# A change to a kernel

A Trainium2 kernel in raw Bass. Each change is traced through the code before it is run; then its result is given, and at the end why.

## The inputs

From the reference program:

~~~python
D_MODEL = 2048
BATCH = 1
SEQ = 512
DEPTH = 1
CHUNK = 64
D_MIX = D_MODEL
N_ATTN_HEADS = 16
HEAD_DIM = 64
D_ATTN = N_ATTN_HEADS * HEAD_DIM
D_RNN = D_MIX - D_ATTN
N_RNN_BLOCKS = 16
RNN_BLOCK = D_RNN // N_RNN_BLOCKS
RNN_CONV_W = 4
RG_C = 8.0
D_FF = 3 * D_MODEL
FFN_CONV_W = 3
Q_BLOCK = 128
EPS = 1e-6
D_IN = 3 * D_ATTN + N_ATTN_HEADS + 2 * D_RNN
SPLITS = (D_ATTN, 2 * D_ATTN, 3 * D_ATTN, 3 * D_ATTN + N_ATTN_HEADS, 3 * D_ATTN + N_ATTN_HEADS + D_RNN)
kernel_name = "fox_rglru_hymba_sandwich_block"
_drawn_inputs = setup_inputs
def setup_inputs(seed: int = 0) -> dict:
    key = jax.random.key(seed)
    ks = jax.random.split(key, 24)
    f32 = jnp.float32
    nrm = lambda k, shape, s: jax.random.normal(k, shape, f32) * s
    gain = lambda k, shape: 1.0 + 0.02 * jax.random.normal(k, shape, f32)
    L = DEPTH
    u = jax.random.uniform(ks[10], (L, D_RNN), f32, 0.9, 0.999)
    a0 = u ** (1.0 / RG_C)
    rg_lambda = jnp.log(a0) - jnp.log1p(-a0)
    return {
        "x": jax.random.normal(ks[0], (BATCH, SEQ, D_MODEL), f32),
        "norm_mix_pre": gain(ks[1], (L, D_MODEL)),
        "w_in": nrm(ks[2], (L, D_MODEL, D_IN), D_MODEL ** -0.5),
        "b_forget": 2.0 + 0.5 * jax.random.normal(ks[3], (L, N_ATTN_HEADS), f32),
        "conv_rnn_w": nrm(ks[4], (L, RNN_CONV_W, D_RNN), RNN_CONV_W ** -0.5),
        "conv_rnn_b": nrm(ks[5], (L, D_RNN), 0.01),
        "w_rg_a": nrm(ks[6], (L, N_RNN_BLOCKS, RNN_BLOCK, RNN_BLOCK), RNN_BLOCK ** -0.5),
        "b_rg_a": nrm(ks[7], (L, D_RNN), 0.01),
        "w_rg_x": nrm(ks[8], (L, N_RNN_BLOCKS, RNN_BLOCK, RNN_BLOCK), RNN_BLOCK ** -0.5),
        "b_rg_x": nrm(ks[9], (L, D_RNN), 0.01),
        "rg_lambda": rg_lambda,
        "norm_attn_out": gain(ks[11], (L, D_ATTN)),
        "norm_rnn_out": gain(ks[12], (L, D_RNN)),
        "w_out": nrm(ks[13], (L, D_MIX, D_MODEL), D_MIX ** -0.5),
        "norm_mix_post": gain(ks[14], (L, D_MODEL)),
        "norm_ffn_pre": gain(ks[15], (L, D_MODEL)),
        "w_gate": nrm(ks[16], (L, D_MODEL, D_FF), D_MODEL ** -0.5),
        "w_up": nrm(ks[17], (L, D_MODEL, D_FF), D_MODEL ** -0.5),
        "conv_ffn_w": nrm(ks[18], (L, FFN_CONV_W, D_FF), FFN_CONV_W ** -0.5),
        "conv_ffn_b": nrm(ks[19], (L, D_FF), 0.01),
        "w_down": nrm(ks[20], (L, D_FF, D_MODEL), D_FF ** -0.5),
        "norm_ffn_post": gain(ks[21], (L, D_MODEL)),
    }
def setup_inputs(seed=0):
    import zlib
    import numpy as np
    out = dict(_drawn_inputs(seed))
    spreads = {}
    factors = {'b_rg_a': 26.838,
     'b_rg_x': 8.0,
     'norm_attn_out': 16.333,
     'norm_rnn_out': 17.232,
     'norm_mix_post': 3.389,
     'norm_ffn_pre': 3.309,
     'conv_ffn_b': 22.862,
     'norm_ffn_post': 16.402}
    for name, (base, spread) in spreads.items():
        noise = np.random.default_rng([zlib.crc32(name.encode()), seed]).standard_normal(out[name].shape)
        drawn = base * np.exp(spread * noise) if base else spread * noise
        out[name] = __import__('jax').numpy.asarray(drawn.astype(out[name].dtype))
    for name, factor in factors.items():
        out[name] = (out[name] * factor).astype(out[name].dtype)
    return out
~~~

## The kernel

This version passes the check below. Parts that the changes do not touch are left out, as marked.

~~~python
from contextlib import ExitStack
import concourse.bass as bass
from concourse import mybir
F32 = mybir.dt.float32
F32R = mybir.dt.float32r
ALU = mybir.AluOpType
ACT = mybir.ActivationFunctionType
AXX = mybir.AxisListType.X
P = 128
S = 512
D = 2048
KT = D // P
# ... lines 13 to 18 left out
QT = S // P
UK = 8
UW = UK * P
# ... lines 22 to 25 left out
U_MIX = 2
U_OUT = U_MIX + PER_PAIR * NP
U_FF = U_OUT + 2 * KT
# ... lines 29 to 31 left out
U_FAST = U_FF + 4 * PLAIN
U_HID = U_FAST + 7 * NS
HS = S // 2
GROUPS = 4
PER_GROUP = FT // 2
NU = U_DOWN + GROUPS * PER_GROUP
N_OUT, N_FF, N_FAST, N_HID = U_OUT - U_MIX, U_FF - U_MIX, U_FAST - U_MIX, U_HID - U_MIX
CH = 3
CK = UK
PAIRS_OUT = KT // 2
ND = CH * PAIRS_OUT
# ... lines 43 to 51 stand in the diff
           ((0, 2), (1, 7), (2, 8), (5, 11), (3, 13), (4, 15), (6, 17)))
SQUARES_BY_ROUND = (0, 0, 0, 2, 5, 8, 10, 12, 14)
# ... lines 54 to 63 left out
MORE = (32, 64)
# ... lines 65 to 86 left out
AFTER_Y = 2 * KT
OPEN = 8
EARLY = 2
X1_STEPS = tuple((k, h) for h in range(2) for k in range(3)) + tuple((k, 2) for k in range(3, KT))
T_ORDER = (0, 1, 4, 5, 6, 7, 2, 3)
LINE = 64
LOG1P = [1.0 / n for n in (15, 13, 11, 9, 7, 5, 3)]
def word(t):
    return t.bitcast(F32)
def at_least(eng, sem, value):
    if isinstance(value, int) and value <= 0:
        return
    eng.wait_ge(sem, value)
# ... lines 100 to 112 left out
def block_kernel(nc, xT, par_d, weights, gate_w, out):
# ... lines 114 to 117 left out
    with ExitStack() as ctx:
        def sb_in(stack, name, shape, dt=F32):
            return stack.enter_context(nc.sbuf_tensor(name, [P, *shape], dt))
        def sb(name, shape, dt=F32):
            return sb_in(ctx, name, shape, dt)
        def sem(name):
            return ctx.enter_context(nc.semaphore(name))
# ... lines 125 to 127 left out
        cols = sb("cols", [2, QT])
        sb("four_cols", [QT])
        raw = sb("raw", [2, UW])
        ones = sb("ones", [P])
        rms = sb("rms", [S])
        sq = sb("sq", [2, S])
        std = sq[:, 1]
        acc = sb("acc", [S])
        ident = sb("ident", [P])
        even_odd = w_all[:, 0:4 * UW + 4 * LINE // 4].rearrange("p (b x) -> p b x", b=2)
        w_hi, w_lo = [[even_odd[:, :, S * c:S * c + S].rearrange("p b (a n) -> p a b n", n=P) for c in (2 + part, part)]
                      for part in range(2)]
        banks = [ctx.enter_context(nc.psum_tensor(f"bank{i}", [P, S], F32)) for i in range(8)]
        PJ, SB, PT = banks[0:2], banks[2:5], banks[5:8]
# ... lines 142 to 148 stand in the diff
        plain.close()
        act_hi = sb("act_hi", [KT, S], F32R)
# ... lines 151 to 195 left out
        start.close()
# ... lines 197 to 203 stand in the diff
        rms_b = sb_in(outp, "rms_b", [S])
        o1 = sb_in(outp, "o1", [S])
        o2 = sb_in(outp, "o2", [S])
        outp.close()
# ... lines 208 to 217 left out
        raw_s24 = sb_in(ffn, "raw_s24", [UW])
        pv = sb_in(ffn, "pv", [HS])
# ... lines 220 to 230 left out
        pu = sb_in(ffn, "pu", [HS])
        ffn.close()
        names = """par_landed hi_done split_done unit_used consts_set zeros_set
# ... lines 234 to 240 left out
            res_landed og_scaled x1_done x1_stored x1sq_done x1sum_ready
            gate_taken tap_done conv_done gelu_done h_done x1_gained t_formed t_hi_done t_split
            a11_landed a12_landed a22_landed s3_half s3_landed s2_done s4_done
            p1_copied pu_done pw_done c22_done c11_taken c12_done c21_done
            diag_done spread_done
# ... lines 246 to 252 stand in the diff
         wf_landed, wf_hi_done, wf_split, f_done, f_low_done, f_taken, f_ready, f_exp,
# ... lines 254 to 264 left out
         p1_copied, pu_done, pw_done, c22_done, c11_taken, c12_done, c21_done,
         diag_done, spread_done,
# ... lines 267 to 273 stand in the diff
        raw_landed = [sem(f"raw_landed{s}") for s in range(2)]
# ... lines 275 to 290 left out
        def col(name, i=0):
            c = COLS[name] + i
            return par[:, c:c + 1] if isinstance(c, int) else par[:, bass.ds(c, 1)]
        def tile_of(t, i, part=slice(0, P)):
# ... lines 295 to 301 left out
        def k_tiles(t):
            return t.rearrange("p (a b n) -> p a b n", b=2, n=P)
        def early(m, part):
            return k_tiles(w_early[:, m, part])
        def x1_cols(h):
            return slice(0, S) if h == 2 else slice(HS * h, HS * h + HS)
# ... lines 308 to 316 left out
        P00, P01, P10, P11 = [act_quadrant(r, n) for r in range(2) for n in range(2)]
        T0, T1, T2, T3 = [t_slot(t) for t in range(4)]
# ... lines 319 to 326 left out
            return last + 7 if c == CH - 1 and n == 6 else last + n
# ... lines 328 to 337 stand in the diff
            c, o = (i - NS) // PAIRS_OUT, (i - NS) % PAIRS_OUT
            u, n = U_DOWN + o // 2 * PER_GROUP + CK * c, o % 2 * 2 * P + r * P
            return weights[u:u + CK].rearrange("u p (t n) -> t p u n", t=2)[kh][:, :, n:n + P]
        def q_place(m):
            return (p1[:], pu[:]) if m < 2 else (sq[:, 0, 0:HS], sq[:, 0, HS:S])
# ... lines 343 to 348 left out
        def _(sp):
# ... lines 350 to 353 left out
            def opening_unit(m):
# ... lines 355 to 357 left out
                four = raw[:, m % 2].rearrange("p (i n) -> p i n", i=4)
# ... lines 359 to 383 left out
            with sp.Fori(1, NP) as p:
                for i, w in enumerate(PAIR_ORDER):
                    sp.wait_ge(split_done, p * PER_PAIR + (i - 1))
                    sp.dma_start(raw[:, i % 2], weights[bass.ds(p * PER_PAIR + (U_MIX + w), 1)].rearrange(
                        "a p n -> p (a n)")).then_inc(raw_landed[i % 2], 16)
            for c, parts in enumerate(OUT_PARTS):
                sp.wait_ge(split_done, N_OUT + c - 1)
                two = raw[:, c % 2].rearrange("p (t n) -> p t n", t=2)
                for half, k0, k1, at in parts:
                    src = weights[U_OUT:U_OUT + 4].rearrange("(t h) p n -> h p t n", h=2)[half]
                    sp.dma_start(two[:, :, P * at:P * (at + k1 - k0)], src[:, :, P * k0:P * k1]).then_inc(
                        raw_landed[c % 2], 16)
            def whole_units(t0, t1):
                with sp.Fori(t0, t1) as t:
                    for s in range(2):
# ... lines 399 to 417 stand in the diff
                    sp.wait_ge(split_done, splits(i, n))
# ... lines 419 to 422 left out
            for i in range(NF):
# ... lines 424 to 430 left out
                if i < NS:
                    sp.dma_start(raw_s1[:, i % 2], weights[u + 2]).then_inc(s1_half[i % 2], 16)
# ... lines 433 to 454 left out
                else:
                    sp.wait_ge(split_done, N_FAST)
                if i < NS:
                    sp.dma_start(raw[:, 1], weights[u + 1]).then_inc(a12_landed, 16)
                else:
                    sp.dma_start(in_k(raw[:, 1]), down_weights(i, 0, 1)).then_inc(a12_landed, 16)
# ... lines 461 to 464 left out
                if i < NS:
                    sp.dma_start(raw_a22[:], weights[u + 3]).then_inc(a22_landed, 16)
                else:
                    sp.dma_start(in_k(raw_a22[:]), down_weights(i, 1, 1)).then_inc(a22_landed, 16)
            for t in range(KT):
# ... lines 470 to 483 stand in the diff
            def load_gates(p):
# ... lines 485 to 489 left out
            pool.memset(ones[:], 1.0).then_inc(consts_set, 1)
            pool.memset(ident[:], 0.0).then_inc(zeros_set, 1)
            pool.memset(mask[:], 0.0).then_inc(zeros_set, 1)
            pool.memset(xr[:, 0:4], 0.0).then_inc(zeros_set, 1)
            pool.memset(acc[:], 0.0).then_inc(zeros_set, 1)
# ... lines 495 to 602 left out
            for i in range(NF):
# ... lines 604 to 626 left out
                    add_to_s1(i + 2)
# ... lines 628 to 636 stand in the diff
                act.wait_ge(raw_landed[s], (u - s) * 8 + (16 + more[s]))
                at_least(act, unit_used, u - 1)
                act.activation(w_hi[s], k_tiles(raw[:, s]), ACT.Copy).then_inc(hi_done, 1)
            def root(n, bank, dst, width=D):
                act.wait_ge(sum_done, n)
                act.activation(dst, bank[:], ACT.Sqrt, scale=1.0 / width, bias=eps[:, 0:1]).then_inc(std_done, 1)
            def pt_his(n, e):
                for b, (c, w) in enumerate(T_BANKS):
                    act.wait_ge(pt_done, n * 3 + (b + 1))
                    act.activation(pt_hi[e][:, c:c + w], HEAD_BANKS[e][b][:, 0:w], ACT.Copy).then_inc(pt_hi_done, 1)
# ... lines 647 to 838 left out
            act.wait_ge(raw_landed[0], (N_OUT + 6) * 8 + 16 + MORE[0])
            act.wait_ge(unit_used, N_OUT + 4)
            act.activation(w_hi[0], k_tiles(raw[:, 0]), ACT.Copy).then_inc(hi_done, 1)
            root(2, PT[1], rms_a[:], DA)
            root(3, PT[2], rms_b[:], DA)
            def out_square(t):
                act.wait_ge(o_done, t + 1)
                act.activation(sq[:, 0], o1[:], ACT.Square).then_inc(osq_done, 1)
            split(N_OUT + 7, 1)
            split(N_OUT + 8, 0)
            out_square(0)
            out_square(1)
            split(N_OUT + 9, 1)
            out_square(2)
# ... lines 853 to 879 stand in the diff
                act.activation(sq[:, 0, x1_cols(h)], o1[:, x1_cols(h)], ACT.Square).then_inc(osq_done, 1)
            def half_root(h, sums):
                q = slice(2 * h, 2 * h + 2)
                act.wait_ge(sum_done, 4 + h)
                act.activation(cols[:, 0, q], sums[:, 0:2], ACT.Sqrt, scale=1.0 / D, bias=eps[:, 0:1]).then_inc(std_done, 1)
# ... lines 885 to 891 stand in the diff
                act.wait_ge(x1_done, step + 1)
                act.activation(act_hi[:, k, c], x1[:, k, c], ACT.Copy, scale=col("g_ffn", k)).then_inc(act_hi_done, 1)
            def x1_whole(k):
                act.activation(og[:, k], x1[:, k], ACT.Square).then_inc(x1sq_done, 1)
                act.dma_start(out[:, k], x1[:, k]).then_inc(x1_stored, 16)
            last_square(0)
            half_root(0, SB[2])
            x1_hi(0)
            x1_hi(1)
# ... lines 901 to 907 stand in the diff
                x1_whole(k)
# ... lines 909 to 918 left out
            def gain_x1(i):
                k = T_ORDER[i]
                act.wait_ge(act_split, AFTER_Y + k + KT // 2 + 4)
# ... lines 922 to 1016 left out
            for i in range(NF):
# ... lines 1018 to 1040 left out
                if NS <= i < NS + 2 * PAIRS_OUT:
# ... lines 1042 to 1050 left out
                    act.activation(Y_STAGE[n % 2][0][:, 0:HS], banks[2 + 3 * (i % 2)][:, 0:HS], ACT.Copy).then_inc(
                        c11_taken, 1)
                hi(i + 1, 0)
                hi(i + 1, 1)
# ... lines 1055 to 1069 stand in the diff
            def split(u, s):
                dve.wait_ge(hi_done, u + 1)
                dve.tensor_tensor(w_lo[s], k_tiles(raw[:, s]), word(w_hi[s]), ALU.subtract).then_inc(split_done, 1)
            def lo_of_scaled(k, src, gain, n):
                dve.wait_ge(act_hi_done, n + 1)
                dve.scalar_tensor_tensor(out=tile_of(act_lo, k), in0=tile_of(src, k), scalar=col(gain, k),
                                         in1=word(tile_of(act_hi, k)), op0=ALU.mult,
                                         op1=ALU.subtract).then_inc(act_split, 1)
            def invert_root(n, dst, src, inverted):
                dve.wait_ge(std_done, n)
                dve.reciprocal(dst, src).then_inc(rms_set, 1)
                dve.wait_ge(rms_set, inverted)
            def invert_half(h):
                q, shape = slice(2 * h, 2 * h + 2), [P, QT // 2, P]
# ... lines 1084 to 1137 left out
            def logits(n, e, p, i0, i1):
# ... lines 1139 to 1145 left out
                for i, (qt, b, bc, c) in list(enumerate(S_SEGS))[i0:i1]:
# ... lines 1147 to 1155 left out
                    diag = sm[:, c + w - P:c + w]
# ... lines 1157 to 1404 left out
            def out_tile(t, s, after_taken=None):
                first, second = OUT_BANKS[s]
                if isinstance(t, int) and t == 0:
                    dve.wait_ge(unit_used, N_OUT + 5)
                else:
                    dve.wait_ge(unit_used, t * 2 + (N_OUT + 2))
                chain(dve.tensor_tensor(o1[:], first[:], rms_a[:], ALU.mult))
                dve.tensor_tensor(o2[:], second[:], rms_b[:], ALU.mult).then_inc(wo_taken, 1)
                if after_taken:
                    after_taken()
                dve.wait_ge(wo_taken, t + 1)
                dve.tensor_tensor(o1[:], o1[:], o2[:], ALU.add).then_inc(o_done, 1)
                dve.wait_ge(o_done, t + 1)
                dve.tensor_scalar(tile_of(og, t), o1[:], col("g_post", t), None, ALU.mult)
                dve.wait_ge(osq_done, t + 1)
                ins = dve.tensor_tensor(acc[:], acc[:], sq[:, 0], ALU.add)
                if isinstance(t, int) and t == KT - 2:
                    ins.then_inc(osum_ready, 1)
                    dve.wait_ge(osum_ready, 1)
                else:
                    chain(ins)
# ... lines 1426 to 1447 left out
            with dve.Fori(1, 3) as i:
                chain.loop(i - 1, 8)
                for m in range(4):
                    split(i * 8 + (N_OUT + 2 * m + 3), 1)
                    out_tile(i * 4 + m, m)
# ... lines 1453 to 1477 stand in the diff
                dve.wait_ge(og_scaled, step + 1)
                dve.tensor_tensor(x1[:, k, c], x1[:, k, c], og[:, k, c], ALU.add).then_inc(x1_done, 1)
            def x1_lo(step):
                k, h = X1_STEPS[step]
                c = x1_cols(h)
                dve.wait_ge(act_hi_done, 2 * KT + step + 1)
                dve.scalar_tensor_tensor(out=act_lo[:, k, c], in0=x1[:, k, c], scalar=col("g_ffn", k),
                                         in1=word(act_hi[:, k, c]), op0=ALU.mult, op1=ALU.subtract).then_inc(act_split, 1)
            dve.wait_ge(last_h0_made, 1)
# ... lines 1487 to 1493 left out
            dve.wait_ge(spread_done, 1)
# ... lines 1495 to 1503 left out
            x1_lo(2)
            invert_half(1)
            dve.wait_ge(spread_done, 2)
# ... lines 1507 to 1525 stand in the diff
                dve.wait_ge(unit_used, used)
                at_least(dve, conv_done, j)
# ... lines 1528 to 1698 left out
            def first_of_b(i):
# ... lines 1700 to 1707 left out
                ya, yb = y_pair(i)
# ... lines 1709 to 1766 left out
            for i in range(NF):
# ... lines 1768 to 1797 left out
                    add_y_square(k)
# ... lines 1799 to 1831 stand in the diff
                (ah, al), (bh, bl) = a, b
                pe.matmul(dst, ah, bh, start=start, stop=False, skip_group_check=goes_on)
                pe.matmul(dst, ah, bl, start=False, stop=False, skip_group_check=goes_on)
                return pe.matmul(dst, al, bh, start=False, stop=stop, skip_group_check=goes_on)
# ... lines 1836 to 1874 left out
            def spread(bank, n, c):
                pe.wait_ge(diag_done, n)
                pe.matmul(bank[:, c], ones[:], sq[:, 0, c], start=True, stop=True).then_inc(spread_done, 1)
            def score_parts(e, qt, b, bc):
                h = slice(HD * e, HD * e + HD)
                q, keys = slice(P * qt, P * qt + P), slice(0, P * (qt + 1))
                dst = HEAD_BANKS[e][b][:, bc:bc + P * (qt + 1)]
                return ((dst, q_hi[h, q], k_hi[h, keys]), (dst, q_hi[h, q], k_lo[h, keys]),
                        (dst, q_lo[h, q], k_hi[h, keys]))
            def scores(heads):
                for i, (qt, b, bc, _) in enumerate(S_SEGS):
                    last = {}
                    for t in range(3):
                        for e in heads:
                            dst, q, k = score_parts(e, qt, b, bc)[t]
# ... lines 1890 to 1893 left out
            def transposes(n, e):
                pe.wait_ge(probs_ready, n + 1)
                at_least(pe, pt_split, n * 3)
                for i, (j, b, bc, _) in enumerate(T_SEGS):
                    for qt in range(j, QT):
                        c = S_COL[qt] + P * j
                        dst = HEAD_BANKS[e][b][:, bc + P * (qt - j):bc + P * (qt - j) + P]
# ... lines 1901 to 2028 left out
            def out_half(t, s, half, middle=None):
                u = t * 2 + (N_OUT + half)
                unit_by_tokens(u, half, half, OUT_BANKS[s][half], True, True, middle)
# ... lines 2032 to 2073 left out
            with pe.Fori(1, KT // 4 - 1) as i:
                for m in range(4):
                    pe.wait_ge(wo_taken, i * 4 + (m - 3))
                    out_half(i * 4 + m, m, 0)
# ... lines 2078 to 2089 stand in the diff
                    ins = pe.matmul(bank[:, j:j + 1], src[:, HS * h + P * j:HS * h + P * j + P], ones[:, 0:1],
                                    start=first and j == 0, stop=last, skip_group_check=True)
                return ins
            def last_quarter(h, half, within=None):
# ... lines 2094 to 2100 left out
            def right_in_first(i):
# ... lines 2102 to 2105 left out
                if i == 6:
                    pe.wait_ge(osq_done, KT)
                    out_sums(0, sq[:, 0], False, True).then_inc(sum_done, 1)
# ... lines 2109 to 2112 left out
            last_quarter(0, 1).then_inc(last_h0_made, 1)
            pe.wait_ge(wo_taken, KT)
            last_quarter(1, 0, right_in_first).then_inc(unit_used, 1)
            last_quarter(1, 1, spread_in_second).then_inc(unit_used, 1)
# ... lines 2117 to 2123 stand in the diff
                    w = (early(m, 0)[:, c // 2, c % 2], early(m, 1)[:, c // 2, c % 2]) if m < EARLY else w_tile(m % 2, c)
                    if h == 2:
# ... lines 2126 to 2131 left out
            out_sums(1, acc, True, False)
            pe.wait_ge(osq_done, KT + 1)
            out_sums(1, sq[:, 0], False, True).then_inc(sum_done, 1)
# ... lines 2135 to 2141 stand in the diff
            x1_step(5)
            for k in range(3, KT):
# ... lines 2144 to 2151 left out
            tile(N_FF + 12, PT[2])
            pe.wait_ge(std_done, 6)
            tile(N_FF + 14, SB[2])
            pe.wait_ge(gate_taken, 3)
# ... lines 2156 to 2161 stand in the diff
                pe.wait_ge(split_done, splits(i, n))
                if i >= NS:
                    pe.wait_ge(tn_split, t_splits((i - NS) // PAIRS_OUT, n))
# ... lines 2165 to 2170 stand in the diff
            def unsplit_product(i, n, region, start):
                w, summed = k_tiles(RAW_OF[n](i)), operand(i, n)[3]
# ... lines 2173 to 2176 left out
                else:
                    landed, each = {0: (a11_landed, 16), 1: (s2_done, 1), 4: (a12_landed, 16), 6: (a22_landed, 16)}[n]
                    pe.wait_ge(landed, each * (i + 1))
                pe.wait_ge(t_landed[n], 16 * ((i - NS) // PAIRS_OUT) + 16)
                for k in range(UK):
                    last = pe.matmul(region, w[:, k // 2, k % 2], summed[:, k], start=start and k == 0, stop=k == UK - 1,
                                     skip_group_check=not start)
# ... lines 2184 to 2189 left out
            for i in range(NF):
# ... lines 2191 to 2201 left out
                if i > 1:
                    pe.wait_ge(c12_done, i - 1)
# ... lines 2204 to 2210 left out
                pe.wait_ge(p1_copied, i + 1)
                one_product(i, 4, a, False)
# ... lines 2213 to 2244 stand in the diff
    import numpy as np
    import concourse.bacc as bacc
# ... lines 2247 to 2259 left out
    weights = np.zeros((NU, P, UW), np.float32)
# ... lines 2261 to 2288 left out
~~~

## The check

Each version is built for the chip and then run in the instruction-level simulator with its race detector on. The run must end, and the outputs must be finite and agree with the reference within bounds. A version can fail by a data race, a semaphore race, a deadlock, NaN or inf, wrong values, a read of memory that it has not written, or a refusal by the build. The simulator fills memory that was never written with NaN and refuses most reads of bytes that still belong to an earlier tile. The race detector takes semaphore waits and drains, with what follows from them, as order. Queue order serves between TensorE's matmuls and transposes, except in the row-tile case below; on another engine it does not order a compute instruction's write after an earlier compute instruction's read, whatever the distance. It also counts as data races, when nothing orders them, two engines on one PSUM bank and 32-partition quadrant, reads included; two matmuls from different row tiles of one tiling mode into one bank and quadrant; and two Pool instructions in which different Q7 cores both read or both write the same 16 partitions, the cores being counted from each operand's start partition. A wait on an engine's compute instruction covers its earlier compute instructions. Most reads of SBUF or PSUM bytes last written under another tensor's name are refused, padding included.

## Change 1, to the kernel above

~~~diff
--- before.py
+++ after.py
@@ -43,9 +43,10 @@
 NF = NS + ND
 HT = FT // 2
 T_PLACE = {0: 0, 2: 1, 4: 2, 5: 3, 3: 4, 1: 5, 6: 6}
-ADD_BY_DVE = (15,)
-ADD_BY_PE = (1, 3, 5, 8, 10, 13)
-ADD_BY_POOL = (0, 2, 4, 6, 7, 9, 11, 12, 14)
+END_PARTS = tuple((t, 1) for t in range(6)) + tuple((t, 2) for t in range(6, KT)) + tuple((t, 0) for t in range(6))
+ADD_BY_DVE = (20, 21)
+ADD_BY_PE = (1, 3, 5, 7, 9, 11, 13, 16, 18)
+ADD_BY_POOL = (0, 2, 4, 6, 8, 10, 12, 14, 15, 17, 19)
 UNSPLIT = {NS: (1, 2, 3, 4, 6), NS + 1: (6,), NS + PAIRS_OUT: (3, 4, 6), NS + 2 * PAIRS_OUT: (3, 4, 6)}
 T_TURNS = (((0, -9), (5, 10), (1, 12), (2, 13), (3, 14), (4, 15), (6, 23)),
            ((0, 2), (1, 7), (2, 8), (5, 11), (3, 13), (4, 15), (6, 17)),
@@ -142,7 +143,7 @@
         HEAD_BANKS = (SB, PT)
         OUT_BANKS = ((SB[0], SB[1]), (SB[2], PJ[1]), (PJ[0], PT[0]), (PT[1], PT[2]))
         LAST_BANKS = ((PT[1], PT[2]), (SB[0], PT[2]))
-        ROOT_BANKS = (PJ[1], SB[2], PT[2])
+        ROOT_BANKS = (PJ[1], SB[2])
         plain = ExitStack()
         act_hi_f32 = sb_in(plain, "act_hi_f32", [KT, S])
         act_lo_f32 = sb_in(plain, "act_lo_f32", [KT, S])
@@ -197,7 +198,8 @@
         outp = ExitStack()
         sb_in(outp, "pad_of_w_early", [LINE // 4])
         w_early = sb_in(outp, "w_early", [EARLY, 2, UW], F32R)
-        sb_in(outp, "rest_of_y_t_place", [KT * S - LINE // 4 - EARLY * 2 * UW])
+        raw_early = sb_in(outp, "raw_early", [EARLY, UW])
+        sb_in(outp, "rest_of_y_t_place", [KT * S - LINE // 4 - EARLY * 3 * UW])
         og = sb_in(outp, "og", [KT, S])
         x1 = sb_in(outp, "x1", [KT, S])
         rms_a = sb_in(outp, "rms_a", [S])
@@ -246,7 +248,7 @@
             s_copied s_added te_ready tq_ready t3_ready te_stored to_stored tq_stored t3_stored
             th_done tn_split ysq2_done yacc_added root_done
             z_done x1_back taken_d taken_p taken_a pe_added
-            last_h0_made
+            last_h0_made root_kept
             stored dve_chain""".split()
         (par_landed, hi_done, split_done, unit_used, consts_set, zeros_set,
          act_hi_done, act_split, sq_done, sq_added, sums_cleared, sum_done, std_done, rms_set,
@@ -267,7 +269,7 @@
          s_copied, s_added, te_ready, tq_ready, t3_ready, te_stored, to_stored, tq_stored, t3_stored,
          th_done, tn_split, ysq2_done, yacc_added, root_done,
          z_done, x1_back, taken_d, taken_p, taken_a, pe_added,
-         last_h0_made,
+         last_h0_made, root_kept,
          stored, dve_chain) = [sem(n) for n in names]
         first_landed, first_hi_done, first_split = [sem(n) for n in ("first_landed", "first_hi_done", "first_split")]
         x_landed = [sem(f"x_landed{c}") for c in range(len(X_CHUNKS))]
@@ -328,10 +330,26 @@
         t2_flat = tsum_f32[:, 2].rearrange("p a k n -> p (a k n)")
         Y_TILES = [gb[:, 0:S], cv[:], up[:], sq[:, 0]] + [t2_flat[:, S * t:S * t + S] for t in range(8)] + [
             h_out[:, 0], h_out[:, 1], y_rest[:], rms[:]]
-        ADD_BANKS = (banks[5], banks[6], banks[7], banks[2], banks[4], banks[3])
+        ADD_BANKS = (banks[6], banks[7], banks[2], banks[4], banks[3])
+        END_SUMS, END_ROOTS = (banks[0], banks[5]), (banks[1], banks[0])
         Y_STAGE = ((rms[:], y_rest[:]), (h_out[:, 0], h_out[:, 1]))
         def x1_place(t):
             return (P11, T3)[t // 8][2 + t // 4 % 2][:, t % 4 * 2:t % 4 * 2 + 2]
+        def x1_half(t, h):
+            return (P11, T3)[t // 8][2 + t // 4 % 2][:, t % 4 * 2 + h]
+        def x1_pair_half(t, h):
+            return (P11, T3)[t // 8][2 + t // 4 % 2][:, t % 4 * 2 + h:t % 4 * 2 + h + 3:2]
+        def end_cols(h):
+            return slice(0, S) if h == 2 else slice(HS * h, HS * h + HS)
+        def end_x1(part):
+            t, h = END_PARTS[part]
+            return x1_place(t) if h == 2 else x1_half(t, h)
+        def end_y(part):
+            t, h = END_PARTS[part]
+            return in_two(Y_TILES[t]) if h == 2 else Y_TILES[t][:, end_cols(h)]
+        def end_bank(n):
+            bank = ADD_BANKS[n % len(ADD_BANKS)]
+            return in_two(bank[:]) if END_PARTS[ADD_BY_PE[n]][1] == 2 else bank[:, 0:HS]
         def in_two(t):
             return t.rearrange("p (a n) -> p a n", n=HS)
         def down_weights(i, r, kh):
@@ -399,19 +417,21 @@
                         sp.wait_ge(split_done, t * 2 + (s - 1))
                         sp.dma_start(raw[:, s], weights[bass.ds(t * 2 + (U_MIX + s), 1)].rearrange(
                             "a p n -> p (a n)")).then_inc(raw_landed[s], 16)
-            def opening_units(m, place):
-                s, half, c = m % 2, m // 4, m % 4 * 2 * P
+            def opening_units(m, dst, landed, parts=1):
+                half, c = m // 4, m % 4 * 2 * P
                 four = weights[U_FF:U_FF + OPEN].rearrange("(i h) p n -> h p i n", h=2)[half][:, :, c:c + 2 * P]
-                sp.wait_ge(split_done, place - 1)
-                sp.dma_start(raw[:, s].rearrange("p (i n) -> p i n", i=4), four).then_inc(raw_landed[s], 16)
-            whole_units((N_OUT + 4) // 2, (N_FF - 4) // 2)
+                dst = dst.rearrange("p (i n) -> p i n", i=4)
+                for n in range(parts):
+                    i = slice(4 // parts * n, 4 // parts * (n + 1))
+                    sp.dma_start(dst[:, i], four[:, i]).then_inc(landed, 16)
+            whole_units((N_OUT + 4) // 2, (N_FF - 8) // 2)
+            sp.wait_ge(act_split, AFTER_Y)
             for m in range(EARLY):
-                opening_units(m, N_FF - 4 + m)
-            for u in range(N_FF - 4, N_FF):
-                sp.wait_ge(split_done, u + EARLY - 1)
-                sp.dma_start(raw[:, u % 2], weights[U_MIX + u]).then_inc(raw_landed[u % 2], 16)
+                opening_units(m, raw_early[:, m], first_landed)
+            whole_units((N_FF - 8) // 2, N_FF // 2)
             for m in range(EARLY, OPEN):
-                opening_units(m, N_FF + m)
+                sp.wait_ge(split_done, N_FF + m - (3 if m < EARLY + 2 else 1))
+                opening_units(m, raw[:, m % 2], raw_landed[m % 2], 2 if m < EARLY + 2 else 1)
             whole_units((N_FF + OPEN) // 2, N_FAST // 2)
             def weights_read(i, n):
                 if split_here(i, n):
@@ -470,14 +490,19 @@
                 sp.wait_ge(x1_stored, 16 * KT)
                 sp.wait_ge(unit_used, N_FAST + 7 * (NF - 1) + 1 + t // 8)
                 sp.dma_start(x1_place(t), in_two(out[:, t])).then_inc(x1_back, 16)
-            for t in range(KT):
-                if t in ADD_BY_DVE:
-                    sp.wait_ge(taken_d, 1 + ADD_BY_DVE.index(t))
-                elif t in ADD_BY_PE:
-                    sp.wait_ge(taken_a, 1 + ADD_BY_PE.index(t))
-                else:
-                    sp.wait_ge(taken_p, 1 + ADD_BY_POOL.index(t))
-                sp.dma_start(in_two(out[:, t]), x1_place(t)).then_inc(stored, 16)
+            def part_added(part):
+                if part in ADD_BY_DVE:
+                    sp.wait_ge(taken_d, 1 + ADD_BY_DVE.index(part))
+                elif part in ADD_BY_PE:
+                    sp.wait_ge(taken_a, 1 + ADD_BY_PE.index(part))
+                else:
+                    sp.wait_ge(taken_p, 1 + ADD_BY_POOL.index(part))
+            for part, (t, h) in enumerate(END_PARTS):
+                part_added(part)
+                if h == 2:
+                    sp.dma_start(in_two(out[:, t]), x1_place(t)).then_inc(stored, 16)
+                elif t % 2:
+                    sp.dma_start(out[:, t - 1:t + 1, end_cols(h)], x1_pair_half(t - 1, h)).then_inc(stored, 16)
             sp.wait_ge(stored, 16 * KT)
         @block.gpsimd
         def _(pool):
@@ -628,9 +653,9 @@
                 if i == NS + 2 * PAIRS_OUT:
                     load_other_y()
             pool.wait_ge(x1_back, 16 * KT)
-            for t in ADD_BY_POOL:
-                pool.wait_ge(z_done, t + 1)
-                pool.tensor_tensor(x1_place(t), x1_place(t), in_two(Y_TILES[t]), ALU.add).then_inc(taken_p, 1)
+            for part in ADD_BY_POOL:
+                pool.wait_ge(z_done, part + 1)
+                pool.tensor_tensor(end_x1(part), end_x1(part), end_y(part), ALU.add).then_inc(taken_p, 1)
         @block.scalar
         def _(act):
             def split(u, s, more=MORE):
@@ -853,27 +878,19 @@
             split(N_OUT + 10, 0)
             out_square(3)
             def split_early(m):
-                place = N_FF - 4 + m
-                act.wait_ge(raw_landed[m % 2], (place - m % 2) * 8 + 16 + MORE[m % 2])
+                act.wait_ge(first_landed, 32 + 16 * EARLY)
                 act.wait_ge(act_split, AFTER_Y)
-                act.activation(early(m, 0), k_tiles(raw[:, m % 2]), ACT.Copy).then_inc(hi_done, 1)
-            def split_late(u):
-                act.wait_ge(raw_landed[u % 2], (u + EARLY - u % 2) * 8 + 16 + MORE[u % 2])
-                act.wait_ge(unit_used, u - 1)
-                act.activation(w_hi[u % 2], k_tiles(raw[:, u % 2]), ACT.Copy).then_inc(hi_done, 1)
+                act.activation(early(m, 0), k_tiles(raw_early[:, m]), ACT.Copy).then_inc(first_hi_done, 1)
             with act.Fori(4, KT - 4) as t:
                 split(t * 2 + (N_OUT + 3), 1)
                 out_square(t)
                 split(t * 2 + (N_OUT + 4), 0)
-            split(N_FF - 5, 1)
-            out_square(KT - 4)
-            split_early(0)
-            split_early(1)
-            split_late(N_FF - 4)
-            split_late(N_FF - 3)
-            out_square(KT - 3)
-            split_late(N_FF - 2)
-            split_late(N_FF - 1)
+            for t in range(KT - 4, KT - 2):
+                split(t * 2 + (N_OUT + 3), 1)
+                out_square(t)
+                split(t * 2 + (N_OUT + 4), 0)
+                split_early(t - (KT - 4))
+            split(N_FF - 1, 1)
             out_square(KT - 2)
             def last_square(h):
                 act.wait_ge(o_done, KT + h)
@@ -885,7 +902,10 @@
             def split_opening(m):
                 act.wait_ge(raw_landed[m % 2], (N_FF + m - m % 2) * 8 + 16 + MORE[m % 2])
                 act.wait_ge(unit_used, N_FF + m - 3)
-                act.activation(w_hi[m % 2], k_tiles(raw[:, m % 2]), ACT.Copy).then_inc(hi_done, 1)
+                act.activation(w_hi[m % 2], k_tiles(raw[:, m % 2]), ACT.Copy).then_inc(hi_done, 1 if m > EARLY else EARLY + 1)
+            def keep_root(h):
+                act.wait_ge(og_scaled, 3 * h + 3)
+                act.activation(rms_a[:, x1_cols(h)], ROOT_BANKS[h][:, x1_cols(h)], ACT.Copy).then_inc(root_kept, 1)
             def x1_hi(step):
                 k, h = X1_STEPS[step]
                 c = x1_cols(h)
@@ -901,7 +921,9 @@
             last_square(1)
             x1_hi(2)
             half_root(1, PJ[0])
+            keep_root(0)
             split_opening(2)
+            keep_root(1)
             for step in range(3, 6):
                 x1_hi(step)
             for k in range(3):
@@ -1055,15 +1077,21 @@
             act.activation(cols[:, 0, 0:1], eps[:, 0:1], ACT.Sqrt)
             ya, yb = Y_TILES[KT - 2], Y_TILES[KT - 1]
             act.wait_ge(yacc_added, KT - 2)
-            for done, src, dst in ((c22_done, yb[:, HS:], pu[:]), (c11_taken, ya[:, 0:HS], sq[:, 1, 0:HS]),
-                                   (c12_done, ya[:, HS:], sq[:, 1, HS:S]), (c21_done, yb[:, 0:HS], pv[:])):
-                act.wait_ge(done, NF)
-                act.activation(dst, src, ACT.Square).then_inc(ysq2_done, 1)
+            act.wait_ge(c22_done, NF)
+            act.activation(pu[:], yb[:, HS:], ACT.Square).then_inc(ysq2_done, 1)
+            act.wait_ge(c11_taken, NF)
+            act.activation(sq[:, 1, 0:HS], ya[:, 0:HS], ACT.Square).then_inc(ysq2_done, 1)
+            act.wait_ge(c12_done, NF)
+            act.activation(sq[:, 1, HS:S], ya[:, HS:], ACT.Square).then_inc(ysq2_done, 1)
             act.wait_ge(sum_done, 7)
-            act.activation(cols[:, 0], banks[0][:, 0:QT], ACT.Sqrt, scale=1.0 / D).then_inc(root_done, 1)
-            for n, t in enumerate(ADD_BY_PE):
+            act.activation(cols[:, 0, 2:4], END_SUMS[0][:, 0:2], ACT.Sqrt, scale=1.0 / D).then_inc(root_done, 1)
+            act.wait_ge(c21_done, NF)
+            act.activation(pv[:], yb[:, 0:HS], ACT.Square).then_inc(ysq2_done, 1)
+            act.wait_ge(sum_done, 8)
+            act.activation(cols[:, 0, 0:2], END_SUMS[1][:, 0:2], ACT.Sqrt, scale=1.0 / D).then_inc(root_done, 1)
+            for n, part in enumerate(ADD_BY_PE):
                 act.wait_ge(pe_added, n + 1)
-                act.activation(x1_place(t), in_two(ADD_BANKS[n][:]), ACT.Copy).then_inc(taken_a, 1)
+                act.activation(end_x1(part), end_bank(n), ACT.Copy).then_inc(taken_a, 1)
         @block.vector
         def _(dve):
             chain = Chain(dve, dve_chain)
@@ -1453,25 +1481,23 @@
                     split(i * 8 + (N_OUT + 2 * m + 4), 0)
                 chain.end_loop(2)
             def split_early(m):
-                dve.wait_ge(hi_done, N_FF - 4 + m + 1)
-                dve.tensor_tensor(early(m, 1), k_tiles(raw[:, m % 2]), word(early(m, 0)), ALU.subtract).then_inc(split_done, 1)
-            def split_late(u):
-                dve.wait_ge(hi_done, u + EARLY + 1)
-                dve.tensor_tensor(w_lo[u % 2], k_tiles(raw[:, u % 2]), word(w_hi[u % 2]), ALU.subtract).then_inc(split_done, 1)
-            split(N_FF - 5, 1)
-            out_tile(KT - 4, 0)
-            split_early(0)
-            split_early(1)
-            split_late(N_FF - 4)
-            split_late(N_FF - 3)
-            out_tile(KT - 3, 1)
-            split_late(N_FF - 2)
-            split_late(N_FF - 1)
+                dve.wait_ge(first_hi_done, m + 2)
+                dve.tensor_tensor(early(m, 1), k_tiles(raw_early[:, m]), word(early(m, 0)), ALU.subtract).then_inc(first_split, 1)
+            def split_opening_2():
+                dve.wait_ge(hi_done, N_FF + 3)
+                dve.tensor_tensor(w_lo[0], k_tiles(raw[:, 0]), word(w_hi[0]), ALU.subtract).then_inc(split_done, EARLY + 1)
+            for t in range(KT - 4, KT - 2):
+                split(N_OUT + 2 * t + 3, 1)
+                out_tile(t, t % 4)
+                split(N_OUT + 2 * t + 4, 0)
+                split_early(t - (KT - 4))
+            split(N_FF - 1, 1)
             out_tile(KT - 2, 2)
             def scale_og(step):
                 k, h = X1_STEPS[step]
                 c = x1_cols(h)
-                dve.tensor_tensor(og[:, k, c], og[:, k, c], ROOT_BANKS[h][:, c], ALU.mult).then_inc(og_scaled, 1)
+                root = rms_a if h == 2 else ROOT_BANKS[h]
+                dve.tensor_tensor(og[:, k, c], og[:, k, c], root[:, c], ALU.mult).then_inc(og_scaled, 1)
             def add_x1(step):
                 k, h = X1_STEPS[step]
                 c = x1_cols(h)
@@ -1507,19 +1533,21 @@
             scale_og(3)
             add_x1(3)
             scale_og(4)
+            scale_og(5)
+            x1_lo(3)
             add_x1(4)
-            x1_lo(3)
-            scale_og(5)
             add_x1(5)
             x1_lo(4)
-            dve.wait_ge(spread_done, 3)
+            dve.wait_ge(root_kept, 2)
             for k in range(3, KT):
                 if k == KT - 2:
                     last_gain(1)
                 scale_og(k + 3)
                 add_x1(k + 3)
                 x1_lo(k + 2)
-                if k >= 4 and k % 2 == 0:
+                if k == 4:
+                    split_opening_2()
+                elif k >= 4 and k % 2 == 0:
                     split(N_FF + k // 2, k // 2 % 2)
             x1_lo(KT + 2)
             def gate_in(j, bank, used):
@@ -1799,33 +1827,47 @@
                 c11_of(i)
                 if i + 1 < NF:
                     form_s2(i + 1)
+                else:
+                    dve.wait_ge(ysq2_done, KT - 2 + 1)
+                    dve.wait_ge(yacc_added, KT - 2)
+                    dve.tensor_tensor(acc[:, HS:], acc[:, HS:], pu[:], ALU.add).then_inc(yacc_added, 1)
+                    dve.wait_ge(ysq2_done, KT - 2 + 2)
+                    dve.tensor_tensor(acc[:, 0:HS], acc[:, 0:HS], sq[:, 1, 0:HS], ALU.add).then_inc(yacc_added, 1)
                 lo(i + 1, 0)
                 c12_of(i)
                 lo(i + 1, 1)
-            dve.wait_ge(ysq2_done, KT - 2 + 1)
-            dve.wait_ge(yacc_added, KT - 2)
-            dve.tensor_tensor(acc[:, HS:], acc[:, HS:], pu[:], ALU.add).then_inc(yacc_added, 1)
             dve.wait_ge(ysq2_done, KT - 2 + 3)
             dve.wait_ge(yacc_added, KT - 1)
-            dve.tensor_tensor(acc[:], acc[:], sq[:, 1], ALU.add).then_inc(yacc_added, 1)
+            dve.tensor_tensor(acc[:, HS:], acc[:, HS:], sq[:, 1, HS:S], ALU.add).then_inc(yacc_added, 1)
+            def end_diagonal(turn, h):
+                q = slice(2 * h, 2 * h + 2)
+                dve.wait_ge(root_done, turn + 1)
+                chain(dve.reciprocal(cols[:, 1, q], cols[:, 0, q]))
+                shape = [P, QT // 2, P]
+                dve.tensor_tensor(raw_s24[:, end_cols(h)].rearrange("p (a b) -> p a b", a=QT // 2),
+                                  ident[:].unsqueeze(1).broadcast_to(shape),
+                                  cols[:, 1, q].unsqueeze(2).broadcast_to(shape), ALU.mult).then_inc(diag_done, 1)
+            def end_scale(part):
+                t, h = END_PARTS[part]
+                c = end_cols(h)
+                y = Y_TILES[t][:, c]
+                dve.scalar_tensor_tensor(out=y, in0=y, scalar=col("g_ffn_post", t), in1=END_ROOTS[0 if h == 1 else 1][:, c],
+                                         op0=ALU.mult, op1=ALU.mult).then_inc(z_done, 1)
+            end_diagonal(0, 1)
             c21_of(NF - 1)
-            dve.wait_ge(root_done, 1)
-            chain(dve.reciprocal(cols[:, 1], cols[:, 0]))
-            diag, shape = raw_s24[:, 0:S], [P, QT // 2, P]
-            for n in range(2):
-                dve.tensor_tensor(diag[:, HS * n:HS * n + HS].rearrange("p (a b) -> p a b", a=QT // 2),
-                                  ident[:].unsqueeze(1).broadcast_to(shape),
-                                  cols[:, 1, QT // 2 * n:QT // 2 * n + QT // 2].unsqueeze(2).broadcast_to(shape),
-                                  ALU.mult).then_inc(diag_done, 1)
             dve.wait_ge(x1_back, 16 * KT)
-            dve.wait_ge(spread_done, 5)
-            for t in range(KT):
-                y = Y_TILES[t]
-                dve.scalar_tensor_tensor(out=y, in0=y, scalar=col("g_ffn_post", t), in1=banks[1][:], op0=ALU.mult,
-                                         op1=ALU.mult).then_inc(z_done, 1)
-                if t in ADD_BY_DVE:
-                    dve.wait_ge(z_done, t + 1)
-                    dve.tensor_tensor(x1_place(t), x1_place(t), in_two(y), ALU.add).then_inc(taken_d, 1)
+            dve.wait_ge(spread_done, 3)
+            for part in range(3):
+                end_scale(part)
+            end_diagonal(1, 0)
+            for part in range(3, 6):
+                end_scale(part)
+            dve.wait_ge(spread_done, 4)
+            for part in range(6, len(END_PARTS)):
+                end_scale(part)
+            for part in ADD_BY_DVE:
+                dve.wait_ge(z_done, part + 1)
+                dve.tensor_tensor(end_x1(part), end_x1(part), end_y(part), ALU.add).then_inc(taken_d, 1)
         @block.tensor
         def _(pe):
             def product(dst, a, b, start, stop, goes_on=False):
@@ -2078,12 +2120,10 @@
                     out_half(i * 4 + m, m, 1)
             for t in range(KT - 4, KT - 1):
                 pe.wait_ge(wo_taken, t - 3)
-                for half in range(2):
-                    if t == KT - 2:
-                        pe.wait_ge(split_done, N_FF - 4 + half + EARLY + 1)
-                    out_half(t, t % 4, half)
+                out_half(t, t % 4, 0)
+                out_half(t, t % 4, 1)
             pe.wait_ge(wo_taken, KT - 4)
-            pe.wait_ge(split_done, N_FF + EARLY)
+            pe.wait_ge(split_done, N_FF)
             def out_sums(h, src, first, last):
                 bank = (SB[2], PJ[0])[h]
                 for j in range(2):
@@ -2117,7 +2157,10 @@
             def x1_step(step):
                 k, h = X1_STEPS[step]
                 m, kt = k // 2, k % 2
-                pe.wait_ge(split_done, N_FF - 4 + m + 1 if m < EARLY else N_FF + m + 1)
+                if m < EARLY:
+                    pe.wait_ge(first_split, m + 2)
+                else:
+                    pe.wait_ge(split_done, N_FF + m + 1)
                 pe.wait_ge(act_split, AFTER_Y + step + 1)
                 for i, bank in enumerate((SB[0], SB[1], PT[0], PT[1])):
                     c = 2 * i + kt
@@ -2135,7 +2178,6 @@
             x1_step(1)
             spread(ROOT_BANKS[1], 2, x1_cols(1))
             pe.wait_ge(wo_taken, KT + 2)
-            spread(ROOT_BANKS[2], 2, x1_cols(2))
             x1_step(2)
             x1_step(3)
             x1_step(4).then_inc(unit_used, 1)
@@ -2156,6 +2198,14 @@
             tile(N_FF + 16, PJ[0])
             pe.wait_ge(h_done, 3)
             tile(N_FF + 18, PJ[1])
+            def half_sums(turn, src, start, stop):
+                for j in range(2):
+                    last = pe.matmul(END_SUMS[turn][:, j:j + 1], src[:, P * j:P * j + P], ones[:, 0:1],
+                                     start=start and j == 0, stop=stop, skip_group_check=True)
+                return last
+            def right_sums():
+                pe.wait_ge(yacc_added, KT + 1)
+                half_sums(0, acc[:, HS:], True, True).then_inc(sum_done, 1)
             def fast_product(i, n, region, start):
                 hi, lo = w_slot(7 * i + n)
                 t_hi, t_lo = operand(i, n)[0:2]
@@ -2165,6 +2215,8 @@
                 for turn, k in enumerate(T_ORDER):
                     if (i, n) == (0, 1):
                         pe.wait_ge(t_split, turn + 1)
+                    if (i, n, turn) == (NF - 1, 6, 5):
+                        right_sums()
                     last = product(region, (hi[:, k // 2, k % 2], lo[:, k // 2, k % 2]), (t_hi[:, k], t_lo[:, k]),
                                    start and turn == 0, turn == UK - 1, not start)
                 last.then_inc(unit_used, 1)
@@ -2213,32 +2265,35 @@
                 pe.wait_ge(c22_done, i + 1)
                 one_product(i, 5, c, False)
                 one_product(i, 6, b, False)
-            def column_sums(src, j0, j1, stop):
-                for j in range(j0, j1):
-                    last = pe.matmul(banks[0][:, j:j + 1], src[:, P * (j - j0):P * (j - j0) + P], ones[:, 0:1],
-                                     start=src is acc and j == 0, stop=stop, skip_group_check=True)
-                return last
+            def end_spread(turn, c):
+                pe.wait_ge(diag_done, 3 + turn)
+                pe.matmul(END_ROOTS[turn][:, c], ones[:], raw_s24[:, c], start=True, stop=True).then_inc(spread_done, 1)
             def place_x1(n):
-                pe.matmul(in_two(ADD_BANKS[n][:]), ident[:], x1_place(ADD_BY_PE[n]), start=True, stop=False)
-            pe.wait_ge(yacc_added, KT)
-            column_sums(acc, 0, QT, False)
+                at_least(pe, taken_a, n - len(ADD_BANKS) + 1)
+                pe.matmul(end_bank(n), ident[:], end_x1(ADD_BY_PE[n]), start=True, stop=False)
+            def add_y(n):
+                part = ADD_BY_PE[n]
+                pe.wait_ge(z_done, part + 1)
+                pe.matmul(end_bank(n), ident[:], end_y(part), start=False, stop=True).then_inc(pe_added, 1)
+            end_spread(0, end_cols(1))
+            pe.wait_ge(c21_done, NF - 1)
+            half_sums(1, acc, True, False)
+            pe.wait_ge(ysq2_done, KT - 2 + 4)
+            half_sums(1, pv, False, True).then_inc(sum_done, 1)
             pe.wait_ge(x1_back, 16 * KT)
-            pe.wait_ge(c21_done, NF - 1)
             place_x1(0)
-            pe.wait_ge(ysq2_done, KT - 2 + 4)
-            column_sums(pv, 0, QT // 2, True).then_inc(sum_done, 1)
+            add_y(0)
             place_x1(1)
-            for n in range(2):
-                c = slice(HS * n, HS * n + HS)
-                pe.wait_ge(diag_done, 3 + n)
-                pe.matmul(banks[1][:, c], ones[:], raw_s24[:, c], start=True, stop=True).then_inc(spread_done, 1)
+            pe.wait_ge(c21_done, NF)
             place_x1(2)
-            pe.wait_ge(c21_done, NF)
-            for n, t in enumerate(ADD_BY_PE):
-                pe.wait_ge(z_done, t + 1)
-                pe.matmul(ADD_BANKS[n][:], ident[:], Y_TILES[t], start=False, stop=True).then_inc(pe_added, 1)
-                if n + 3 < len(ADD_BY_PE):
-                    place_x1(n + 3)
+            end_spread(1, slice(0, S))
+            add_y(1)
+            add_y(2)
+            place_x1(3)
+            for n in range(3, len(ADD_BY_PE)):
+                add_y(n)
+                if n + 1 < len(ADD_BY_PE):
+                    place_x1(n + 1)
 def kernel(x, norm_mix_pre, w_in, b_forget, conv_rnn_w, conv_rnn_b, w_rg_a, b_rg_a, w_rg_x, b_rg_x, rg_lambda,
            norm_attn_out, norm_rnn_out, w_out, norm_mix_post, norm_ffn_pre, w_gate, w_up, conv_ffn_w, conv_ffn_b,
            w_down, norm_ffn_post):
~~~

### Trace

1. The diff in order.
 - Constants: END_PARTS gives 22 parts (0-5 are right halves of tiles 0-5, 6-15 whole tiles 6-15, 16-21 left halves of tiles 0-5). The ADD_BY_* tuples now index parts.
 - ROOT_BANKS drops PT[2].
 - raw_early is carved out of the `rest_of_y_t_place` pad.
 - New semaphore root_kept. ADD_BANKS loses banks[5]. END_SUMS = (banks[0], banks[5]), END_ROOTS = (banks[1], banks[0]).
 - sp: the early openings go to raw_early on first_landed; the units around N_FF are reordered; the last stores go by part.
 - pool: the final adds go by part.
 - act: split_early on first_hi_done, hi_done raised by 3 once, keep_root, ending in two turns.
 - dve: split_early on first_split, split_opening_2 by 3, scale_og from rms_a, ending in halves.
 - pe: waits on first_split, half_sums, end_spread, place_x1 and add_y.

2. Partition of the parts. DVE (20,21), PE (1,3,5,7,9,11,13,16,18), Pool (0,2,4,6,8,10,12,14,15,17,19): 2+9+11 = 22, with no repeats. The stores: ten whole tiles give 160. Right halves at odd t (1,3,5) give three DMAs, left halves three more: 96. The sum is 256 = 16*KT, which is the last wait. A pair store at t=1 runs after parts 0 and 1 were waited on in the loop, so both halves of the pair are ready. `x1_pair_half(t-1, h)` takes indices t%4*2+h and +2 with step 3:2: for t=0, h=1 it is 1:4:2 = 1,3. For t=2 (t%4=2) it is 4+1=5:8:2 = 5,7. For t=4 it is the next slot, 1,3. The shapes [P,2,HS] match `out[:, t-1:t+1, cols]`.

3. Pad size. `KT*S - LINE//4 - EARLY*3*UW` = 8192 - 16 - 6144 = 2032 columns, positive. Old: 8192-16-4096 = 4080. raw_early is 2048 columns, so og and x1 keep their places. What did this place hold before? w_early sits over a region whose earlier owner must be finished. Its earlier guard was `act.wait_ge(act_split, AFTER_Y)` before writing w_early. The sp now waits `act_split, AFTER_Y` before the DMA into raw_early. The name `rest_of_y_t_place` says the earlier tenant is y_t, of KT*S columns, read by the activation split that act_split counts to 2*KT. act_split to 32 means that DVE's low splits of all 32 tiles are complete, and each such instruction reads the source. The ACT hi reads precede it by `act_hi_done`. So the order closes for the visible readers. The place of the wait in sp: after `whole_units((N_OUT+4)//2, (N_FF-8)//2)`. No cycle: act_split AFTER_Y is needed before the out-projection's later matmuls in any case.

4. Units around N_FF. N_FF = N_OUT+2*KT = N_OUT+32. whole_units covers units N_OUT+4..N_FF-9, then N_FF-8..N_FF-1; the wait in it is split_done ≥ u-1. The raw_landed count for `split(u,s)` is (u-s)*8 + 16 + more[s], one DMA of 16 for every second unit. Old: the openings 0,1 sat at places N_FF-4, N_FF-3, and the last four units were shifted by 2, then opening m at place N_FF+m. In the old code the places were N_FF+2 units through opening 1, then m=2 at N_FF+2. So raw_landed[0] at place N_FF+2 had (N_FF+2)*8+16+MORE. New: places N_FF and N_FF+1 are missing, which is one DMA per slot (16). Openings 2 and 3 are made with parts=2, so each adds 32: raw_landed[0] after opening 2 equals units through N_FF-2, i.e. (N_FF-2)*8+16+MORE, plus 32 = (N_FF+2)*8+16+MORE. That equals the wait of split_opening(2). For opening 3 the slot 1 count is the same. The counts from opening 4 on are in step with the old ones.

5. Semaphore race on a two-part DMA: both parts increment by 16 and the waiter waits the total of all outstanding, so only full completion meets it. For the earlier split(N_FF-2, 0) the wait is (N_FF-2)*8+16+MORE; could parts of opening 2 fill it? They start after `split_done ≥ N_FF+m-3` = N_FF-1 for m=2, which means unit N_FF-2 is split, hence landed. For m=3: N_FF, so all units are split. For m=4: N_FF+3. For m=5: N_FF+4.

6. hi_done and split_done jumps. Unit u's DVE split waits hi_done ≥ u+1 and increments split_done to u+1. After unit N_FF-1 both stand at N_FF. split_opening(2): `.then_inc(hi_done, 1 if m > EARLY else EARLY + 1)` with m=2 adds 3 → N_FF+3. DVE split_opening_2 waits N_FF+3 and lifts split_done by 3 → N_FF+3. PE for m=2 waits N_FF+3. Opening 3: hi_done N_FF+4, `split(N_FF+3,1)` waits N_FF+4. The old loop made split for k=4 → u=N_FF+2, s=0, k=6 → N_FF+3, s=1; the new one gives k=4 to split_opening_2. The old split_early increments moved split_done by 2 before; the final count agrees. The sp wait for m=4, split_done ≥ N_FF+3, is met by opening 2, the last reader of raw[:,0].

7. Does sp deadlock at m=4? It needs split_opening_2 on DVE, at k=4 in the x1 loop. DVE gets there after root_kept 2. ACT's order: half_root(1), keep_root(0) (waits og_scaled 3), split_opening(2), keep_root(1) (og_scaled 6), x1_hi(3..5).
 DVE: scale_og(3), add_x1(3), scale_og(4), scale_og(5), x1_lo(3), add_x1(4), add_x1(5), x1_lo(4), wait root_kept 2.
 x1_lo(3) waits act_hi_done for x1_hi(3), which follows keep_root(1), which needs og_scaled 6. scale_og(5) now stands before x1_lo(3), which provides it. In the old order x1_lo(3) preceded scale_og(5) and would have blocked; the swap resolves this.
 scale_og(3) follows spread_done 2, which needs PE: x1_step(0), x1_step(1), spread(ROOT_BANKS[1]). x1_step(1) needs act_split AFTER_Y+2, i.e. x1_lo(0), x1_lo(1), which are before in DVE's line (x1_lo(2) is printed before invert_half(1)). And invert_half(1) waits std_done of half_root(1), before keep_root(0). split_opening(2) waits unit_used ≥ N_FF-1 and raw landed.

8. `act.wait_ge(unit_used, N_FF + m - 3)` for m=2: N_FF-1. unit_used counts PE's consumed units. w_hi[0] was last read by unit N_FF-2 (s=0), the last-tile's half 0: `last_quarter(1,0).then_inc(unit_used)` and (1,1) then. If unit N_FF-2 is used at N_FF-1, slot 0 is free. Slot 1: m=3 waits N_FF. m=4 waits N_FF+1: `x1_step(4).then_inc(unit_used,1)` is seen. That increment is unchanged. split_opening_2 writes w_lo[0] after hi_done, hence after the wait; DVE's order to PE's reads follows by transitivity.

9. keep_root's writes. `rms_a[:, x1_cols(h)]` is written by ACT from ROOT_BANKS[h] columns. rms_a was read by DVE in out_tile (`o1 = first*rms_a`) and, after it, for the last tile. keep_root(0) waits og_scaled 3, made by DVE after those reads, and a wait on an engine's compute instruction covers its earlier compute instructions. PSUM collision: ACT reads PJ[1] (h=0) while DVE reads ROOT_BANKS[1] = SB[2]; different banks. For h=0, does DVE still read PJ[1] after og_scaled 3? scale_og(0..2) are the h=0 steps (X1_STEPS 0-2). None later. For h=1, scale_og(3..5) complete at 6. PE later writes those banks: `tile(N_FF+14, SB[2])`, `tile(N_FF+18, PJ[1])`; the former followed `pe.wait_ge(std_done, 6)`. Is ACT's keep_root(1) read of SB[2] ordered before tile(N_FF+14)? PE has done x1_step(15+...) first: act_split for k≥3 needs x1_lo of those steps, after DVE's root_kept 2. All x1 steps precede the tiles on PE. Ordered. PT[2] loses its spread, and `scale_og` no longer reads it: `tile(N_FF+12, PT[2])` keeps its place and remains safe.
 SB[2] also holds half_root's sums in columns 0:2 (out_sums 0) and PJ[0] those of h=1. ROOT_BANKS[1]=SB[2] columns 256..511 by spread(…,2) with start=True; unchanged from before.

10. spread_done counts. Old: 2 by halves, 3 by the PT[2] spread, 5 by two at the end. New: 1, 2, then end_spread 3, 4. DVE waits 3 and 4. diag_done: spread(…,1) and (…,2), then end 3+turn = 3, 4; end_diagonal increments twice. Consistent. The removed spread used diag n=2 with sq[:,0]; whole-width use is now rms_a. rms_a columns 0:256 and 256:512 are both written before root_kept 2.

11. Early split. first_landed: `32 + 16*EARLY` = 64, while two DMAs of one part add 32 to it. Its earlier value must be 32, and `first_hi_done ≥ m+2` = 2 and first_split ≥ m+2 imply an earlier one each. The opening lines that make 32 are left out; opening_unit(m) and "first_*" names fit with two parts or DMAs of the first unit. The wait is for the total, so any order among the two DMAs meets it only when both have landed. If the omitted total were other than 32 the wait would hang or pass early; the unseen lines decide this.
 ACT: split_early(0) after t=12, split_early(1) after t=13. DVE: split_early(0) waits first_hi_done 2, split_early(1) 3. PE m<2: first_split ≥ 2, 3, matching. sp places these DMAs after unit N_FF-9, with act_split complete, and does not wait on ACT for them. No cycle.

12. Old loops: `act.Fori(4, KT-4)` gives t=4..11 with split units N_OUT+11..N_OUT+26. Then t=12: units N_OUT+27 = N_FF-5, N_OUT+28; t=13: N_FF-3, N_FF-2; then split(N_FF-1,1), out_square(14). DVE: Fori 1..3 covers t=4..11, then t=12 with s=0, t=13 with s=1, and tile 14 with 2. OUT_BANKS match PE's t%4. split's wait unit_used u-1: unit N_FF-2 needs N_FF-3 used = units through N_FF-4 = N_OUT+28, tile 14 half 0; PE gives that once wo_taken is ≥ 11. Does DVE's split(N_OUT+28), in t=12's turn after out_tile(12), come before PE needs it? Yes, the same cadence as the loop. PE's `pe.wait_ge(split_done, N_FF)` before the last tile replaces N_FF+EARLY. unit_by_tokens is left out in its waits, but the loop uses it with its own split waits.

13. The ending, ACT: ysq2_done order: pu (1), sq left (2), sq right (3), then after sum_done 7 the root, then pv (4). DVE for i=NF-1: waits ysq2 15 = KT-2+1 between c11_of and lo; yacc_added KT-2 → 15; ysq2 16, then acc left → 16. ACT's first three squares need yacc_added KT-2 and c22, c11 and c12, which DVE issues before it waits for each. The right half: c12_of, ysq2 ≥ 17, yacc ≥ 15, then 17 = KT+1, which right_sums waits for.

14. Deadlock question: right_sums sits inside product 6 of NF-1 at turn 5. Could yacc 17 need product 6? c21_of is after end_diagonal in DVE's line, and pv follows c21_done NF, so the finish of product 6 is needed only by c21. c12_of's own waits are left out; old PE issued 5 into c and 6 into b, and c21_done, awaited last, is what stands for b. sum_done 7 → root_done 1 → end_diagonal(0,1) → c21_of → pv (ysq2 18) → half_sums → sum_done 8 → root_done 2. PE meanwhile: end_spread(0) needs diag 3, made before c21_of. Then add_y(0) needs z_done 2, given by end_scale(0..2) before end_diagonal(1,0). place_x1(1), (2), end_spread(1) needs diag 4. add_y(1) needs z_done 4, add_y(2) 6: parts 3-5 are scaled without spread_done 4. No cycle.

15. PSUM. half_sums: j=0 start clears the bank's bits, j=1 overwrites; the pv pair adds. banks[0] is rewritten by end_spread(1) after ACT's root, through root_done and diag_done. banks[5] has sums only, after c21_done NF-1. ADD_BANKS 6, 7 before c21_done NF, bank 2 after it, as NF-1 owns 2-4. Reuse: place_x1(5) waits taken_a 1 for bank 6, place_x1(8) waits 4 for index 3. DVE reads banks 1 and 0 while PE writes others.

16. raw_s24 is now overwritten before c21_of. Who still reads it? Its splits for NF-1 precede product 6's `split_done` wait, and root_done 1 follows that product's turn 5. The write is ordered. The dummy Sqrt into cols[:,0,0:1] is ordered before the later write through ysq2 18 and sum_done 8.

17. Finding: every traced count closes. The riskiest access is ACT's overwriting of rms_a from root banks that PE later reuses; `act.wait_ge(og_scaled, 3 * h + 3)` and `dve.wait_ge(root_kept, 2)` close it. What remains open is the unseen first_landed base of 32 and the waits inside c12_of. The forecast is that the version passes.

Verdict before the run: it passes the check (chance of passing: 77 in 100).

### Result

The version passed the check.

## Why change 1 passed

A near version failed with a data race:

~~~text
PsumBankConflict: PSUM bank conflict (core 0): Activation READ(bank4) and the earlier DVE READ(bank4) both use PSUM bank 4, partitions 0-31, and nothing orders them: the earlier instruction is DVE instruction #854 and engine Activation is only synchronized with DVE instructions through #853.
Prior Instruction I-6095 : DVE TensorTensor wait:S[spread_done]>=2 out=[dt.float32@og_set+256:[[8192, 128], [1, 256]]] in=[dt.float32@og_set+256:[[8192, 128], [1, 256]], dt.float32@bank4_set+256:[[512, 128], [1, 256]]] op=AluOpType.mult  update:S[og_scaled]++1
[cut]
~~~

From that version to this one:

~~~diff
--- before.py
+++ after.py
@@ -905,5 +905,5 @@
                 act.activation(w_hi[m % 2], k_tiles(raw[:, m % 2]), ACT.Copy).then_inc(hi_done, 1 if m > EARLY else EARLY + 1)
             def keep_root(h):
-                act.wait_ge(spread_done, h + 1)
+                act.wait_ge(og_scaled, 3 * h + 3)
                 act.activation(rms_a[:, x1_cols(h)], ROOT_BANKS[h][:, x1_cols(h)], ACT.Copy).then_inc(root_kept, 1)
             def x1_hi(step):
@@ -1534,7 +1534,7 @@
             add_x1(3)
             scale_og(4)
+            scale_og(5)
+            x1_lo(3)
             add_x1(4)
-            x1_lo(3)
-            scale_og(5)
             add_x1(5)
             x1_lo(4)
~~~

The easiest place to break was the new ACT read of a root bank that DVE is still reading. `keep_root(1)` copies `ROOT_BANKS[1]`, which is `SB[2]` or bank 4, while `scale_og(3)` to `scale_og(5)` multiply by columns of the same bank.

In the near version `keep_root` waited on `spread_done`, `h + 1`. That orders ACT after the PE write, but DVE's reads wait on the same write, so nothing ordered the two readers. The message names bank 4 and a DVE multiply that waits `spread_done` >= 2 at `og` offset 256. That is likely `scale_og(3)`; the Activation read is likely `keep_root(1)`. The rule is in the check and the message: two engines on one bank and 32-partition quadrant, reads included. The Trainium skill's PSUM page lists ScalarE read against VectorE read too.

`act.wait_ge(og_scaled, 3 * h + 3)` now needs 6 for h=1, so all three reads are complete. For h=0 the printed order already helped: ACT's `x1_hi(2)` waits `x1_done` 3, after `scale_og(2)`.

The second hunk keeps this wait from deadlocking. `x1_lo(3)` needs `x1_hi(3)`, which stands behind `keep_root(1)`; with `scale_og(5)` after `x1_lo(3)` the count would stop at 5. That mixture was not run.

The trace in hindsight. The forecast was right. Step 9 decided it, by matching og_scaled 3 and 6 to the last DVE reads of PJ[1] and SB[2]; step 7 added that the new order of `scale_og(5)` and `x1_lo(3)` avoids a block. Step 8 is wrong for m=4: `x1_step(4)` is k=1 and reads opening 0 from `w_early`, so unit_used N_FF+1 does not show that slot 0, which PE reads as opening 2 at k=4 and 5, is free; the call that splits opening 4 is not printed.

Step 11 rested on an unprinted base of 32 for `first_landed`, step 13 on unprinted c11, c12 and c22 code, step 15 on NF-1 using banks 2-4 while `NS` is left out, and steps 3 and 16 on unseen earlier readers of the pad and of `raw_s24`. The pass settles these for the simulator run, with no race, hang or wrong value; it settles nothing about the chip.

To carry over. When a change adds a second engine as reader of a PSUM bank, check that it waits on the first reader's completion and not only on the writer's. Then check that the other engine can reach that count before anything queued behind the new wait is needed.
